# GLA phase: intra-chunk level products computed per head on half-partition operands, with the matching query buffer, score layout, zeroing and semaphore counts

A Trainium2 kernel in raw Bass, reviewed for correctness before it was run.

## The reference

~~~python
import jax, jax.numpy as jnp
from jax import lax
import numpy as np
D_MODEL = 1024
BATCH = 1
SEQ = 2048
DEPTH = 1
DEC_BATCH = 1
DEC_SEQ = 64
PAST_LEN = 512
CHUNK = 64
GLA_HEADS = 4
GLA_DK = 64
GLA_DV = 128
GLA_GATE_RANK = 16
GLA_TAU = 16.0
GLA_W = GLA_HEADS * GLA_DV
GLA_KW = GLA_HEADS * GLA_DK
SB_HEADS = 4
SB_DH = 64
SB_W = SB_HEADS * SB_DH
SB_QBLOCK = 128
SB_KBLOCK = 128
CONV_CH = 256
CONV_W = 3
MIX_W = GLA_W + SB_W + CONV_CH
D_FF = 4 * D_MODEL
LN_EPS = 1e-5
DEEPNORM_ALPHA = (2 * DEPTH) ** 0.25
DEEPNORM_BETA = (8 * DEPTH) ** -0.25
SPLITS = (GLA_KW, GLA_KW, GLA_W, GLA_W, GLA_GATE_RANK, SB_W, SB_W, SB_W, CONV_CH, CONV_CH, CONV_CH)
N_IN = GLA_KW * 2 + GLA_W * 2 + GLA_GATE_RANK + SB_W * 3 + CONV_CH * 3
kernel_name = "hymba_gla_stickbreak_shortconv_deepnorm_step"
def layer_norm(x, g, b):
    xf = x.astype(jnp.float32)
    mu = xf.mean(-1, keepdims=True)
    var = jnp.square(xf - mu).mean(-1, keepdims=True)
    return ((xf - mu) * lax.rsqrt(var + LN_EPS) * g + b).astype(x.dtype)
def split_cols(z):
    outs, idx = [], 0
    for n in SPLITS:
        outs.append(z[..., idx:idx + n])
        idx += n
    return outs
def gla_chunk(S, q, k, v, lg):
    C = q.shape[2]
    b = jnp.cumsum(lg, axis=2)
    causal = jnp.tril(jnp.ones((C, C), dtype=bool))
    diff = b[:, :, :, None, :] - b[:, :, None, :, :]
    decay = jnp.exp(jnp.where(causal[None, None, :, :, None], diff, -jnp.inf))
    att = jnp.einsum('bhtk,bhsk,bhtsk->bhts', q, k, decay)
    o = (jnp.einsum('bhtk,bhkv->bhtv', q * jnp.exp(b), S)
         + jnp.einsum('bhts,bhsv->bhtv', att, v))
    b_last = b[:, :, -1:, :]
    S_new = (jnp.exp(b_last[:, :, 0, :])[..., None] * S
             + jnp.einsum('bhsk,bhsv->bhkv', k * jnp.exp(b_last - b), v))
    return S_new, o
def gla_seq(S0, q, k, v, lg):
    B, T = q.shape[0], q.shape[1]
    C = min(CHUNK, T)
    n = T // C
    def to_blocks(a):
        return a.reshape(B, n, C, a.shape[2], a.shape[3]).transpose(1, 0, 3, 2, 4)
    S_fin, o = lax.scan(lambda S, xs: gla_chunk(S, *xs), S0,
                        (to_blocks(q), to_blocks(k), to_blocks(v), to_blocks(lg)))
    o = o.transpose(1, 0, 3, 2, 4).reshape(B, T, GLA_HEADS, GLA_DV)
    return S_fin, o
def sb_block(q, q_pos, k, v):
    B, Qb, K = q.shape[0], q.shape[1], k.shape[1]
    nb = K // SB_KBLOCK
    k_pos = jnp.arange(K, dtype=jnp.int32)
    z = jnp.einsum('bqhd,bkhd->bhqk', q, k).astype(jnp.float32) * (SB_DH ** -0.5)
    mask = k_pos[None, :] < q_pos[:, None]
    lk = jnp.where(mask, jax.nn.log_sigmoid(-z), 0.0)
    lkb = lk.reshape(B, SB_HEADS, Qb, nb, SB_KBLOCK)
    later = (jnp.arange(SB_KBLOCK)[:, None] > jnp.arange(SB_KBLOCK)[None, :]).astype(jnp.float32)
    after_in = jnp.einsum('bhqnj,js->bhqns', lkb, later, precision=lax.Precision.HIGHEST)
    bsum = lkb.sum(-1)
    suff = bsum.sum(-1, keepdims=True) - jnp.cumsum(bsum, axis=-1)
    after = (after_in + suff[..., None]).reshape(B, SB_HEADS, Qb, K)
    A = jnp.exp(jnp.where(mask, jax.nn.log_sigmoid(z) + after, -jnp.inf))
    return jnp.einsum('bhqk,bkhd->bqhd', A.astype(v.dtype), v)
def sb_attention(q, k, v, past_len):
    B, T = q.shape[0], q.shape[1]
    Qb = min(SB_QBLOCK, T)
    n = T // Qb
    outs = []
    for i in range(n):
        q_pos = past_len + i * Qb + jnp.arange(Qb, dtype=jnp.int32)
        kend = past_len + (i + 1) * Qb
        kpad = -(-kend // SB_KBLOCK) * SB_KBLOCK
        kk, vv = k[:, :kend], v[:, :kend]
        if kpad > kend:
            padw = ((0, 0), (0, kpad - kend), (0, 0), (0, 0))
            kk, vv = jnp.pad(kk, padw), jnp.pad(vv, padw)
        outs.append(sb_block(q[:, i * Qb:(i + 1) * Qb], q_pos, kk, vv))
    return jnp.concatenate(outs, axis=1).reshape(B, T, SB_W)
def short_conv(u, prev, w):
    T = u.shape[1]
    up = jnp.concatenate([prev.astype(u.dtype), u], axis=1)
    y = w[CONV_W - 1] * up[:, CONV_W - 1:CONV_W - 1 + T]
    for i in range(CONV_W - 1):
        y = y + w[i] * up[:, i:i + T]
    return y, up[:, -(CONV_W - 1):]
def token_mixer(x, w_in, w_gate_up, b_gate, gla_norm_g, conv_w, w_out,
                past_k, past_v, S0, conv_prev, past_len):
    B, T, _ = x.shape
    f32 = jnp.float32
    gq, gk, gv, gr, glow, sq, sk, sv, cb, cc, ch = split_cols(x @ w_in)
    def heads(a, h):
        return a.reshape(B, T, h, -1)
    lg = jax.nn.log_sigmoid((glow @ w_gate_up + b_gate).astype(f32)) / GLA_TAU
    S_fin, go = gla_seq(S0.astype(f32),
                        heads(gq, GLA_HEADS).astype(f32) * (GLA_DK ** -0.5),
                        heads(gk, GLA_HEADS).astype(f32),
                        heads(gv, GLA_HEADS).astype(f32),
                        heads(lg, GLA_HEADS))
    go = go * lax.rsqrt(jnp.mean(go * go, axis=-1, keepdims=True) + LN_EPS)
    go = go.reshape(B, T, GLA_W).astype(x.dtype) * gla_norm_g * jax.nn.silu(gr)
    k_new, v_new = heads(sk, SB_HEADS), heads(sv, SB_HEADS)
    if past_k is None:
        k_all, v_all = k_new, v_new
    else:
        k_all = jnp.concatenate([past_k.astype(k_new.dtype), k_new], axis=1)
        v_all = jnp.concatenate([past_v.astype(v_new.dtype), v_new], axis=1)
    so = sb_attention(heads(sq, SB_HEADS), k_all, v_all, past_len)
    cy, conv_state = short_conv(cc * ch, conv_prev, conv_w)
    co = cb * cy
    out = jnp.concatenate([go, so, co], axis=-1) @ w_out
    return out, k_new, v_new, S_fin.astype(x.dtype), conv_state
def setup_inputs(seed: int = 0) -> dict:
    key = jax.random.key(seed)
    ks = jax.random.split(key, 24)
    def nrm(k, shape, s=1.0):
        return jax.random.normal(k, shape, jnp.float32) * s
    return {
        "x_prompt": nrm(ks[0], (BATCH, SEQ, D_MODEL)),
        "x_sample": nrm(ks[1], (DEC_BATCH, DEC_SEQ, D_MODEL)),
        "cache_sb_k": nrm(ks[2], (DEPTH, DEC_BATCH, PAST_LEN, SB_HEADS, SB_DH)),
        "cache_sb_v": nrm(ks[3], (DEPTH, DEC_BATCH, PAST_LEN, SB_HEADS, SB_DH)),
        "state_gla": nrm(ks[4], (DEPTH, DEC_BATCH, GLA_HEADS, GLA_DK, GLA_DV), 2.0),
        "state_conv": nrm(ks[5], (DEPTH, DEC_BATCH, CONV_W - 1, CONV_CH)),
        "ln_in_g": 1.0 + nrm(ks[6], (D_MODEL,), 0.02),
        "ln_in_b": nrm(ks[7], (D_MODEL,), 0.02),
        "w_in": nrm(ks[8], (DEPTH, D_MODEL, N_IN), D_MODEL ** -0.5),
        "w_gate_up": nrm(ks[9], (DEPTH, GLA_GATE_RANK, GLA_KW), GLA_GATE_RANK ** -0.5),
        "b_gate": nrm(ks[10], (DEPTH, GLA_KW), 0.02),
        "gla_norm_g": 1.0 + nrm(ks[11], (DEPTH, GLA_W), 0.02),
        "conv_w": nrm(ks[12], (DEPTH, CONV_W, CONV_CH), CONV_W ** -0.5),
        "w_out": nrm(ks[13], (DEPTH, MIX_W, D_MODEL), MIX_W ** -0.5 * DEEPNORM_BETA),
        "ln1_g": 1.0 + nrm(ks[14], (DEPTH, D_MODEL), 0.02),
        "ln1_b": nrm(ks[15], (DEPTH, D_MODEL), 0.02),
        "w_up": nrm(ks[16], (DEPTH, D_MODEL, D_FF), D_MODEL ** -0.5),
        "w_down": nrm(ks[17], (DEPTH, D_FF, D_MODEL), D_FF ** -0.5 * DEEPNORM_BETA),
        "ln2_g": 1.0 + nrm(ks[18], (DEPTH, D_MODEL), 0.02),
        "ln2_b": nrm(ks[19], (DEPTH, D_MODEL), 0.02),
    }
def reference(x_prompt, x_sample, cache_sb_k, cache_sb_v, state_gla, state_conv,
              ln_in_g, ln_in_b, w_in, w_gate_up, b_gate, gla_norm_g, conv_w, w_out,
              ln1_g, ln1_b, w_up, w_down, ln2_g, ln2_b):
    def trunk(x, c_k, c_v, s_gla, s_conv):
        B = x.shape[0]
        past_len = 0 if c_k is None else c_k.shape[2]
        x = layer_norm(x, ln_in_g, ln_in_b)
        ks_, vs_, gs_, cs_ = [], [], [], []
        for l in range(DEPTH):
            if c_k is None:
                pk, pv = None, None
                S0 = jnp.zeros((B, GLA_HEADS, GLA_DK, GLA_DV), jnp.float32)
                cprev = jnp.zeros((B, CONV_W - 1, CONV_CH), x.dtype)
            else:
                pk, pv, S0, cprev = c_k[l], c_v[l], s_gla[l], s_conv[l]
            mix, kn, vn, Sf, cst = token_mixer(x, w_in[l], w_gate_up[l], b_gate[l], gla_norm_g[l],
                                               conv_w[l], w_out[l], pk, pv, S0, cprev, past_len)
            x = layer_norm(DEEPNORM_ALPHA * x + mix, ln1_g[l], ln1_b[l])
            ff = jnp.square(jax.nn.relu(x @ w_up[l])) @ w_down[l]
            x = layer_norm(DEEPNORM_ALPHA * x + ff, ln2_g[l], ln2_b[l])
            ks_.append(kn); vs_.append(vn); gs_.append(Sf); cs_.append(cst)
        return x, jnp.stack(ks_), jnp.stack(vs_), jnp.stack(gs_), jnp.stack(cs_)
    y_prompt, k_p, v_p, gla_p, conv_p = trunk(x_prompt, None, None, None, None)
    y_sample, k_s, v_s, gla_s, conv_s = trunk(x_sample, cache_sb_k, cache_sb_v, state_gla, state_conv)
    return (y_prompt, y_sample, k_p, v_p, gla_p, conv_p, k_s, v_s, gla_s, conv_s)
_drawn_inputs = setup_inputs
def setup_inputs(seed=0):
    import zlib
    import numpy as np
    out = dict(_drawn_inputs(seed))
    spreads = {}
    factors = {'cache_sb_k': 18.695,
     'b_gate': 6.314,
     'gla_norm_g': 23.69,
     'ln1_g': 2.75,
     'ln1_b': 2.758,
     'ln2_g': 8.42,
     'ln2_b': 8.247,
     'cache_sb_v': 3.32,
     'state_conv': 3.028}
    for name, (base, spread) in spreads.items():
        noise = np.random.default_rng([zlib.crc32(name.encode()), seed]).standard_normal(out[name].shape)
        drawn = base * np.exp(spread * noise) if base else spread * noise
        out[name] = __import__('jax').numpy.asarray(drawn.astype(out[name].dtype))
    for name, factor in factors.items():
        out[name] = (out[name] * factor).astype(out[name].dtype)
    return out
~~~

## The kernel before

This version passed the check below.

Parts that the change does not touch are left out, as marked.

~~~python
from contextlib import ExitStack
import numpy as np
import concourse.bass as bass
import concourse.mybir as mybir
F32 = mybir.dt.float32
F32R = mybir.dt.float32r
I32 = mybir.dt.int32
ALU = mybir.AluOpType
ACT = mybir.ActivationFunctionType
P = 128
D = 1024
KT = D // P
SEQ, DEC, PAST = 2048, 64, 512
T = SEQ + DEC
D_FF = 4 * D
HEADS, DK, DV = 4, 64, 128
CHUNK = 64
RANK = 16
TAU = 16.0
SBH, SBD = 4, 64
CONV_CH = 256
LN_EPS = 1e-5
ALPHA = 2.0 ** 0.25
MASKED = -1e30
C_GQ, C_GK, C_GV, C_GR, C_GL = 0, 256, 512, 1024, 1536
C_SQ, C_SK, C_SV, C_CB, C_CC, C_CH = 1552, 1808, 2064, 2320, 2576, 2832
Z_GQ, Z_GK, Z_GR, Z_GL, Z_SQ, Z_CB, Z_CC, Z_CH, Z_ROWS = 0, 256, 512, 1024, 1056, 1312, 1568, 1824, 2080
GROUPS = [(0, 512), (512, 512), (1024, 512), (1536, 576)]
NMAX = 576
# ... lines 30 to 34 left out
TILES = [(t, min(P, T - t)) for t in range(0, T, P)]
class Scope:
# ... lines 37 to 46 left out
    def sb(self, name, shape, dt=F32):
        return self.stack.enter_context(self.nc.sbuf_tensor(f"{self.tag}_{name}", shape, dt))
    def ps(self, name, shape):
        return self.stack.enter_context(self.nc.psum_tensor(f"{self.tag}_{name}", shape, F32))
    def sem(self, name):
        self.semaphores.append(self.nc.alloc_semaphore(f"{self.tag}_{name}"))
# ... lines 53 to 55 left out
class OutputStores:
    def __init__(self, nc):
# ... lines 58 to 61 left out
        self.rows = self.scope.sems("rows", 5)
def load_row_broadcast(eng, dst, row, sem):
    eng.dma_start(dst, row.rearrange("(o d) -> o d", o=1).to_broadcast([P, D])).then_inc(sem, 16)
NF = 4
NCH = D_FF // P // NF
PLAIN = NCH - 1
PRODUCTS = ((0, "b11", "a11"), (1, "b21", "a12"), (2, "t2", "s2"), (3, "t1", "s1"), (4, "t3", "s3"), (5, "b22", "s4"), (6, "t4", "a22"))
DOWN_UNITS = ("b11", "b21", "t2", "t1", "t3", "b22", "b12", "t4")
BLOCKS = ("a11", "a12", "a22", "s1", "s2", "s3", "s4")
# ... lines 71 to 74 left out
def phase_in(nc, a, x_tile, xn_dram, zt_dram, gv_dram, mixt_dram, ks_dram, vs_dram, wd_dram, k_p, v_p, k_s, v_s, lasting):
    WW = 528
    WSTAGE, OUTS, BANKS = 4, 6, 6
    QSCALE = DK ** -0.5
# ... lines 79 to 81 left out
    NCH = len(chunks)
    s = Scope(nc, "p1")
    with s:
# ... lines 85 to 102 left out
        S = s.sem
# ... lines 104 to 121 left out
        NT = n
# ... lines 123 to 375 left out
        def _(dve):
            dve.memset(cu[:, :, 0:2], 0.0).then_inc(conv_step, 1)
            for what, *at in order:
# ... lines 379 to 392 left out
                elif what == "norm_b":
# ... lines 394 to 397 left out
                    if j >= 2:
                        dve.wait_ge(xn_out[sl], 16 * (j // 2))
                        dve.wait_ge(turned, 2 * (j - 1))
                    dve.scalar_tensor_tensor(out=xn[:c, sl, :], in0=xs[:c, sl, :], scalar=mv[:c, sl, 0:1], in1=g_b[:c, :], op0=ALU.subtract, op1=ALU.mult).then_inc(scaled, 1)
                    dve.wait_ge(rstd_done, j + 1)
                    dve.wait_ge(scaled, j + 1)
                    dve.scalar_tensor_tensor(out=xn[:c, sl, :], in0=xn[:c, sl, :], scalar=rstd[:c, sl:sl + 1], in1=b_b[:c, :], op0=ALU.mult, op1=ALU.add).then_inc(normed, 1)
                elif what == "turn":
                    j = at[0]
# ... lines 407 to 412 left out
                elif what == "w":
# ... lines 414 to 420 left out
                    if w == 0:
                        dve.wait_ge(small_in, 48)
                        dve.tensor_scalar(gn[:], gn[:], QSCALE, None, ALU.mult).then_inc(gn_scaled, 1)
                elif what == "unit":
                    i = at[0]
# ... lines 426 to 432 left out
                    elif kind == "silu":
                        slot, h = outb[:, slot_no[i] % OUTS, :u["n"]], u["m0"] // P
                        dve.wait_ge(a_out, a_no[i])
                        dve.wait_ge(gn_scaled, 1)
                        dve.scalar_tensor_tensor(out=slot, in0=ps[:, :u["n"]], scalar=gn[:, h:h + 1], in1=slot, op0=ALU.mult, op1=ALU.mult).then_inc(d_out, 1)
                    elif kind == "ch":
                        x, o, n_step = u["x"], u["o"], conv_no[i] + 1
# ... lines 440 to 450 left out
                        for c, n, at_u in pieces(u):
                            dve.tensor_tensor(cu[:, x, at_u + 2:at_u + 2 + n], ps[:, c:c + n], cy[:, x, o + c:o + c + n], ALU.mult).then_inc(d_out, 1)
                        dve.wait_ge(d_out, d_no[i])
                        if u["g"]:
                            dve.wait_ge(d_out, d_no[max(k for k in cb_of.values() if k < i)])
                        for c, n, at_u in pieces(u):
                            y = cy[:, x, o + c:o + c + n]
                            if at_u == 514:
                                dve.wait_ge(prev_in, 32)
                            dve.tensor_scalar(y, cu[:, x, at_u + 2:at_u + 2 + n], cw[:, x, 2:3], None, ALU.mult).then_inc(conv_step, 1)
                            for w in range(2):
                                n_step += 1
                                dve.wait_ge(conv_step, n_step)
                                dve.scalar_tensor_tensor(out=y, in0=cu[:, x, at_u + w:at_u + w + n], scalar=cw[:, x, w:w + 1], in1=y,
                                                         op0=ALU.mult, op1=ALU.add).then_inc(conv_step, 1)
                            n_step += 1
                    elif kind == "cb":
# ... lines 468 to 471 left out
                        for c, cnt, _ in pieces(u):
                            dve.tensor_tensor(outb[:, slot_no[i] % OUTS, c:c + cnt], ps[:, c:c + cnt], cy[:, x, o + c:o + c + cnt], ALU.mult).then_inc(d_out, 1)
                elif what == "kturn":
                    i = at[0]
# ... lines 476 to 559 left out
        def _(pe):
            pe.wait_ge(ident_loaded, 16)
            for what, *at in order:
# ... lines 563 to 581 left out
                elif what == "unit":
# ... lines 583 to 588 left out
                    for k in range(KT):
                        if i == by_chunk[gc][0]:
                            pe.wait_ge(wlo_done, KT * gc + k + 1)
                        tok = slice(u["o"], u["o"] + u["n"])
                        hx, lx = xh[:, g % 2, k, tok], xl[:, g % 2, k, tok]
                        if "tile" in u:
                            mm = split_product(pe, ps_m[:u["n"], i % BANKS, :], hx, lx, wh[:, gc % 2, k, :512], wl[:, gc % 2, k, :512], k == 0, k == KT - 1)
                        else:
                            col = slice(u["m0"], u["m0"] + u["mw"])
                            if u["m0"] == 512:
                                pe.matmul(ps_m[:u["mw"], i % BANKS, :u["n"]], wg[:, k, :], hx, start=k == 0, stop=False)
# ... lines 600 to 603 left out
def phase_gla(nc, a, zt_dram, gv_dram, mixt_dram, lasting):
    GG = [(g * 512, 512) for g in range(SEQ // 512)] + [(SEQ, DEC)]
    NG = len(GG)
    NL = len(LEVELS)
    QSCALE = DK ** -0.5
    EX, VS = 3, 3
    BY_ROWS = 2
    s = Scope(nc, "p2")
    with s:
        ident, ones = s.sb("ident", [P, P]), s.sb("ones", [P, P])
        masks = s.sb("masks", [P, NL * 64 + P])
        starts = s.sb("starts", [P, 512])
        eps = s.sb("eps", [P, 1])
        wgu = s.sb("wgu", [2 * RANK, 256])
        bg = s.sb("bg", [P, 2])
        glow = s.sb("glow", [2 * RANK, 2, 512])
        gq, gk = s.sb("gq", [P, 2, 2, 512]), s.sb("gk", [P, 2, 2, 512])
        gy, ga = s.sb("gy", [P, 2, 512]), s.sb("ga", [P, 2, 512])
        bc = s.sb("bc", [P, 2, 2, 512])
        ex = s.sb("ex", [P, EX, 2, 512])
        att = s.sb("att", [P, 2, 2, 4, 2, P])
        eb = s.sb("eb", [P, 2, 2, 512])
        qb = s.sb("qb", [P, EX, 2, 2, 256])
        qs = s.sb("qs", [P, 2, 2, 2, 512])
        ksf = s.sb("ksf", [P, 2, 2, 512])
        gg = s.sb("gg", [P, 2, 4, 512])
        v = s.sb("v", [P, VS, 512])
        kt = s.sb("kt", [P, 2, 256])
        st = s.sb("st", [P, 3, 2, P])
        sq, rn = s.sb("sq", [P, 512]), s.sb("rn", [P, 512])
        on = s.sb("on", [P, 2, 4, P])
        ps_g = s.ps("ps_g", [P, 512])
        ps_l = s.ps("ps_l", [P, 2, 512])
        ps_k = s.ps("ps_k", [P, 512])
        ps_s = s.ps("ps_s", [P, 2, 512])
        ps_o = s.ps("ps_o", [P, 2, 512])
        S = s.sem
        gate_in, consts_in, consts_set = S("gate_in"), S("consts_in"), S("consts_set")
        group_in, gg_in = s.sems("group_in", 2), s.sems("gg_in", 2)
        v_in = s.sems("v_in", VS)
# ... lines 644 to 647 left out
        ks_arg, ks_exp, ks_done = S("ks_arg"), S("ks_exp"), S("ks_done")
        lev_arg, lev_exp, lev_mul, lev_mm, lev_put, put_a = (S(n) for n in ("lev_arg", "lev_exp", "lev_mul", "lev_mm", "lev_put", "put_a"))
        k_turned, k_out, kv_mm, st_new = S("k_turned"), S("k_out"), S("kv_mm"), S("st_new")
        inter_done, intra_done = S("inter_done"), S("intra_done")
# ... lines 652 to 654 left out
        def level_blocks(g):
            nt = max(1, GG[g][1] // P)
            found = [(li, list(range(nt))) for li in range(NL)]
            return found + [(NL, list(range(x, min(nt, x + 2)))) for x in range(0, nt, 2)]
        tiles, chunks, group_tiles = [], [], []
        for g, (t0, n) in enumerate(GG):
# ... lines 661 to 717 left out
        FIRST_STREAM = len(chunks) - 1
# ... lines 719 to 742 left out
        lev_by_no = {n: k for k, n in lev_no.items()}
        def halves(x, g, hs, n):
            y = x[:, :, :n].rearrange("p a (b two h) -> p a b two h", two=2, h=hs)
            return y[:, :, :, 0, :], y[:, :, :, 1, :]
        block = s.stack.enter_context(nc.Block())
# ... lines 748 to 786 left out
            sp.dma_start(a["gla_state_p"][0, 0].rearrange("(a two) k v -> (two k) a v", two=2), st[:, FIRST_STREAM % 2, :, :]).then_inc(st_out, 16)
            sp.dma_start(a["gla_state_s"][0, 0].rearrange("(a two) k v -> (two k) a v", two=2), st[:, (FIRST_STREAM + 1) % 2, :, :]).then_inc(st_out, 16)
            sp.wait_ge(st_out, 32)
            for q in range(2):
                sp.wait_ge(on_st[q], 16 * len([j for j in range(len(tiles)) if j % 2 == q]))
        @block.scalar
        def _(act):
            act.preload_act_table_set("natural_log_exp_and_others")
            with nc.allow_non_contiguous_dma(reason="a few values by partition"):
                act.dma_start(bg[:], a["b_gate"][0].rearrange("(a p) -> p a", p=P)).then_inc(gate_in, 16)
            for dst, src in ((starts[:], a["chunk_start"][:, :512]), (masks[:], a["level_masks"]), (ident[:], a["ident"]), (ones[:], a["ones"])):
                act.dma_start(dst, src).then_inc(consts_in, 16)
            act.wait_ge(consts_set, 5)
            act.wait_ge(gate_in, 48)
            for step, *at in order:
                if step == "gate":
                    g = at[0]
                    n = GG[g][1]
                    if g:
                        act.wait_ge(cum_done, 2 * g)
                    for p in range(2):
                        act.wait_ge(gate_mm, 2 * g + p + 1)
                        act.activation(gy[:, p, :n], ps_g[:, :n], ACT.Identity, bias=bg[:, p:p + 1]).then_inc(gate_y, 1)
                    act.wait_ge(gate_y, 2 * g + 2)
                    if g:
# ... lines 812 to 829 left out
                elif step == "level_arg" and at[1] < NL:
                    g, li = at
                    n, x = GG[g][1], lev_no[(g, li)]
                    act.wait_ge(lev_arg, 2 * (x - g + 1))
                    act.activation(ex[:, x % EX, :, :n], ex[:, x % EX, :, :n], ACT.Exp, scale=1.0 / TAU).then_inc(lev_exp, 1)
                elif step == "level_put" and at[1] < BY_ROWS:
                    g, li = at
                    n = GG[g][1]
                    b, w, nt, hs = bank_no[(g, li, 0)], min(P, n), max(1, n // P), LEVELS[li]
                    wo = w // 2
                    if g >= 2 and li == 0:
                        act.wait_ge(o_mm, tiles_before[g - 1])
                    for e in range(2):
                        act.wait_ge(lev_mm, 2 * b + e + 1)
                        dst = att[:, g % 2, e, :nt, :, :w].rearrange("p a h t -> p (a h) t")
                        for x in range(w // (2 * hs)):
                            rows = slice(2 * hs * x, 2 * hs * x + hs)
                            put = act.activation(dst[rows, :, 2 * hs * x + hs:2 * hs * x + 2 * hs],
                                                 ps_l[rows, e, :2 * nt * wo].rearrange("p (x t) -> p x t", x=2 * nt)[:, :, hs * x:hs * x + hs], ACT.Copy)
                        put.then_inc(put_a, 1)
                elif step == "turn":
                    j = at[0]
                    m = tiles[j][2]
                    act.wait_ge(k_turned, j + 1)
                    if j >= 2:
                        act.wait_ge(kv_mm, tiles[j - 2][3][-1] + 1)
                    act.activation(kt[:m, j % 2, :], ps_k[:m, 0:256], ACT.Copy).then_inc(k_out, 1)
# ... lines 857 to 864 left out
                    j = at[0]
                    m = tiles[j][2]
                    act.wait_ge(n_mm, j + 1)
                    if j:
                        act.wait_ge(o_norm, j)
                    act.activation(rn[:, :4 * m], ps_g[:, :4 * m], ACT.Ln, scale=QSCALE * QSCALE / DV, bias=eps[:, :]).then_inc(n_ln, 1)
                    act.wait_ge(n_ln, j + 1)
                    act.activation(rn[:, :4 * m], rn[:, :4 * m], ACT.Exp, scale=-0.5).then_inc(n_exp, 1)
        @block.vector
        def _(dve):
            dve.memset(eps[:], LN_EPS).then_inc(consts_set, 1)
            dve.memset(st[:, 0, :, :], 0.0).then_inc(consts_set, 1)
            dve.memset(att[:], 0.0).then_inc(consts_set, 1)
            dve.wait_ge(consts_in, 64)
            for step, *at in order:
                if step == "gate_sum":
                    g = at[0]
                    n, q = GG[g][1], g % 2
                    dve.wait_ge(gate_ln, g + 1)
                    dve.scalar_tensor_tensor(out=gy[:, :, :n], in0=gy[:, :, :n], scalar=0.0, in1=ga[:, :, :n], op0=ALU.min, op1=ALU.subtract)\
                       .then_inc(gate_l, 1)
                    dve.wait_ge(gate_l, g + 1)
                    for p in range(2):
                        dve.tensor_tensor_scan(bc[:, q, p, :n], starts[:, :n], gy[:, p, :n], 0.0, ALU.mult, ALU.add).then_inc(cum_done, 1)
                    dve.wait_ge(cum_done, 2 * g + 2)
                    b4 = bc[:, q, :, :n].rearrange("p a (c t) -> p a c t", t=CHUNK)
                    k4 = ksf[:, q, :, :n].rearrange("p a (c t) -> p a c t", t=CHUNK)
                    if g >= 2:
                        dve.wait_ge(k_turned, tiles_before[g - 1])
                    dve.tensor_tensor(k4, b4[:, :, :, CHUNK - 1:CHUNK].to_broadcast([P, 2, n // CHUNK, CHUNK]), b4, ALU.subtract).then_inc(ks_arg, 1)
                elif step == "decay":
                    g = at[0]
                    n, q = GG[g][1], g % 2
                    dve.wait_ge(eb_done, g + 1)
                    if g >= 2:
                        dve.wait_ge(o_mm, tiles_before[g - 1])
                    dve.wait_ge(group_in[q], 48 * (g // 2 + 1))
                    dve.wait_ge(consts_set, 5)
                    for e in range(2):
                        r = slice(64 * e, 64 * e + 64)
                        dve.tensor_tensor(qs[r, q, :, e, :n], eb[r, q, :, :n], gq[r, q, :, :n], ALU.mult).then_inc(qs_done, 1)
                    dve.wait_ge(ks_exp, g + 1)
                    dve.tensor_tensor(ksf[:, q, :, :n], ksf[:, q, :, :n], gk[:, q, :, :n], ALU.mult).then_inc(ks_done, 1)
                elif step == "level_arg" and at[1] < NL:
                    g, li = at
                    n, x, q = GG[g][1], lev_no[(g, li)], g % 2
                    hs = LEVELS[li]
                    b1, b2 = halves(bc[:, q], g, hs, n)
                    e1, e2 = halves(ex[:, x % EX], g, hs, n)
                    cut = b1[:, :, :, hs - 1:hs].to_broadcast([P, 2, n // (2 * hs), hs])
                    if x >= EX:
                        dve.wait_ge(lev_mm, last_bank[lev_by_no[x - EX]])
                    dve.tensor_tensor(e1, cut, b1, ALU.subtract).then_inc(lev_arg, 1)
                    dve.tensor_tensor(e2, b2, cut, ALU.subtract).then_inc(lev_arg, 1)
                elif step == "level_mul" and at[1] < NL:
                    g, li = at
                    n, x, q = GG[g][1], lev_no[(g, li)], g % 2
                    hs = LEVELS[li]
                    dve.wait_ge(lev_exp, x - g + 1)
                    e1, e2 = halves(ex[:, x % EX], g, hs, n)
                    k1, _ = halves(gk[:, q], g, hs, n)
                    _, q2 = halves(gq[:, q], g, hs, n)
                    dve.tensor_tensor(e1, e1, k1, ALU.mult).then_inc(lev_mul, 1)
                    dve.wait_ge(consts_set, 5)
                    if x >= EX:
                        dve.wait_ge(lev_mm, last_bank[lev_by_no[x - EX]])
                    for e in range(2):
                        r = slice(64 * e, 64 * e + 64)
                        dve.tensor_tensor(qb[r, x % EX, :, e, :n // 2].rearrange("p a (b h) -> p a b h", h=hs), e2[r], q2[r], ALU.mult).then_inc(lev_mul, 1)
                elif step == "level_put" and at[1] >= BY_ROWS:
                    g, li = at
                    n = GG[g][1]
                    if g >= 2 and li == BY_ROWS:
                        dve.wait_ge(o_mm, tiles_before[g - 1])
                    for (lj, ts) in level_blocks(g):
                        if lj != li:
                            continue
                        b, w, nt = bank_no[(g, li, ts[0])], min(P, n), len(ts)
                        for e in range(2):
                            dve.wait_ge(lev_mm, 2 * b + e + 1)
                            if li == NL and e == 0:
                                dve.wait_ge(lev_put, put_no[2 * b - 1][1])
                            if li < NL:
                                dst = att[:w, g % 2, e, ts[0]:ts[0] + nt, :, :w].rearrange("p a h t -> p (a h) t")
                                hs, wo = LEVELS[li], w // 2
                                nb = w // (2 * hs)
                                for_pairs = dst.rearrange("p x (b two h) -> p x b two h", two=2, h=hs)[:, :, :, 1, :]
                                data = ps_l[:w, e, :2 * nt * wo].rearrange("p (x b h) -> p x b h", x=2 * nt, h=hs)
                                mk = masks[:w, 64 * li:64 * li + wo].bitcast(I32).rearrange("p (b h) -> p b h", h=hs).unsqueeze(1).to_broadcast([w, 2 * nt, nb, hs])
                            else:
                                for_pairs = att[:w, g % 2, :, ts[0]:ts[0] + nt, e, :w]
                                data = ps_l[:w, e, :2 * nt * w].rearrange("p (x a t) -> p x a t", x=2, a=nt)
                                mk = masks[:w, 64 * NL:64 * NL + w].bitcast(I32).unsqueeze(1).unsqueeze(1).to_broadcast([w, 2, nt, w])
                            dve.copy_predicated(for_pairs, mk, data).then_inc(lev_put, 1)
                elif step == "state":
                    c = at[0]
                    ct, x = chunks[c]
                    g, i, m, cs = tiles[ct]
                    q, end = g % 2, i * P + x * CHUNK + CHUNK - 1
                    dve.wait_ge(kv_mm, c + 1)
                    dve.wait_ge(consts_set, 5)
                    if c == FIRST_STREAM:
                        dve.wait_ge(st_in, 16)
                    if c:
                        dve.wait_ge(st_new, c)
                        pt, px = chunks[c - 1]
                        if px == len(tiles[pt][3]) - 1:
                            dve.wait_ge(o_mm, pt + 1)
                        else:
                            dve.wait_ge(inter_done, inter_no[c - 1])
                    for p in range(2):
                        ins = dve.scalar_tensor_tensor(out=st[:, (c + 1) % 2, p, :], in0=st[:, before(c), p, :], scalar=eb[:, q, p, end:end + 1],
                                                       in1=ps_s[:, c % 2, P * p:P * p + P], op0=ALU.mult, op1=ALU.add)
                    ins.then_inc(st_new, 1)
                elif step == "norm":
# ... lines 980 to 986 left out
                    dve.tensor_tensor(on[:, j % 2, :, :m], ps_o[:, j % 2, :4 * m].rearrange("p (h t) -> p h t", h=4),
                                      rn[:, :4 * m].rearrange("p (h t) -> p h t", h=4), ALU.mult).then_inc(o_norm, 1)
                    dve.wait_ge(o_norm, j + 1)
                    dve.tensor_tensor(on[:, j % 2, :, :m], on[:, j % 2, :, :m], gg[:, q, :, i * P:i * P + m], ALU.mult).then_inc(o_gate, 1)
        @block.tensor
        def _(pe):
            pe.wait_ge(gate_in, 48)
            gates_seen = tiles_seen = 0
            for step, *at in order:
                if step == "gate":
# ... lines 997 to 999 left out
                    for p in range(2):
                        if gates_seen:
                            pe.wait_ge(gate_y, gates_seen)
                        if tiles_seen:
                            pe.wait_ge(n_ln, tiles_seen)
                        pe.matmul(ps_g[:, :n], wgu[:, P * p:P * p + P], glow[:, g % 2, :n], start=True, stop=True).then_inc(gate_mm, 1)
                        gates_seen += 1
                elif step == "level_product":
                    g, li = at
                    x = lev_no[(g, li)]
                    w = min(P, GG[g][1])
                    if li < NL:
                        pe.wait_ge(lev_mul, 3 * (x - g + 1))
                    for (lj, ts) in level_blocks(g):
                        if lj != li:
                            continue
                        b = bank_no[(g, li, ts[0])]
                        for e in range(2):
                            if b:
                                pe.wait_ge(*put_no[2 * b - 2 + e])
                            for n, t in enumerate(ts):
                                cols = slice(t * P, t * P + w)
                                if li < NL:
                                    wo = w // 2
                                    mm = pe.matmul(ps_l[:w, e, n * w:n * w + w], ex[:, x % EX, e, cols], qb[:, x % EX, e, :, t * wo:t * wo + wo],
                                                   start=n == 0, stop=n == len(ts) - 1, skip_group_check=True)
                                    continue
                                r = slice(64 * e, 64 * e + 64)
                                for pr in range(2):
                                    at_ = (pr * len(ts) + n) * w
                                    mm = pe.matmul(ps_l[:w, e, at_:at_ + w], gk[r, g % 2, pr, cols], gq[r, g % 2, pr, cols],
                                                   start=n + pr == 0, stop=n + pr == len(ts), skip_group_check=True)
                            mm.then_inc(lev_mm, 1)
                elif step == "turn":
                    j = at[0]
                    g, i, m, cs = tiles[j]
                    pe.wait_ge(consts_in, 64)
                    pe.wait_ge(ks_done, g + 1)
                    if j:
                        pe.wait_ge(k_out, j)
# ... lines 1040 to 1042 left out
                elif step == "kv":
# ... lines 1044 to 1047 left out
                    for x, c in enumerate(cs):
                        r = slice(64 * x, 64 * x + 64)
                        if c >= 2:
                            pe.wait_ge(st_new, c - 1)
                        for p in range(2):
                            for e in range(2):
                                h = 2 * p + e
                                mm = pe.matmul(ps_s[64 * e:64 * e + 64, c % 2, P * p:P * p + P], kt[r, j % 2, 64 * h:64 * h + 64],
                                               v[r, j % VS, P * h:P * h + P], start=True, stop=True, skip_group_check=True)
                        mm.then_inc(kv_mm, 1)
                elif step == "intra":
# ... lines 1059 to 1065 left out
                    for h in range(HEADS):
                        mm = pe.matmul(ps_o[:, j % 2, h * m:h * m + m], v[:m, j % VS, P * h:P * h + P], att[:m, g % 2, h // 2, i, h % 2, :m],
                                       start=h == 0, stop=False, skip_group_check=True)
                    if m == 64:
                        mm.then_inc(intra_done, 1)
                        pe.wait_ge(intra_done, 1)
                elif step == "inter":
                    c = at[0]
                    j, x = chunks[c]
                    g, i, m, cs = tiles[j]
                    q = g % 2
                    pe.wait_ge(qs_done, 2 * (g + 1))
                    if c == FIRST_STREAM:
                        pe.wait_ge(st_in, 16)
                    elif c:
                        pe.wait_ge(st_new, c)
                    else:
                        pe.wait_ge(consts_set, 5)
                    cols = slice(i * P + x * CHUNK, i * P + x * CHUNK + CHUNK)
                    for pr in range(2):
                        mm = pe.matmul(ps_o[:, j % 2, 2 * m * pr:2 * m * pr + 2 * m].rearrange("p (e t) -> p e t", e=2)[:, :, x * CHUNK:x * CHUNK + CHUNK],
                                       st[:, before(c), pr, :], qs[:, q, pr, :, cols], start=False, stop=x == len(cs) - 1 and pr == 1, skip_group_check=True)
                    mm.then_inc(o_mm if x == len(cs) - 1 else inter_done, 1)
                elif step == "squares":
                    j = at[0]
                    m = tiles[j][2]
                    pe.wait_ge(sq_done, j + 1)
                    pe.wait_ge(gate_y, gates_seen)
                    if j:
                        pe.wait_ge(n_ln, j)
                    pe.matmul(ps_g[:, :4 * m], ones[:, :], sq[:, :4 * m], start=True, stop=True).then_inc(n_mm, 1)
                    tiles_seen = j + 1
        @block.gpsimd
        def _(pool):
            pool.memset(qs[:], 0.0).then_inc(consts_set, 1)
            pool.memset(qb[:], 0.0).then_inc(consts_set, 1)
def phase_tail(nc, a, zt_dram, mixt_dram, xn_dram, ks_dram, vs_dram, wd_dram, wp_dram, y_tile, lasting):
    BF16 = mybir.dt.bfloat16
    WRING, WSTG, DB = 4, 2, 5
    SIG, KEEP, AW = 2, 3, 3
    SCALE = SBD ** -0.5
    KEYS = SEQ + PAST + DEC
    NG = len(GROUPS)
    s = Scope(nc, "p3")
    with s:
        ident = s.sb("ident", [P, P])
        g_b, b_b = s.sb("g_b", [P, D]), s.sb("b_b", [P, D])
        xh = s.sb("xh", [P, KT, NMAX], F32R)
# ... lines 1114 to 1137 left out
        S = s.sem
# ... lines 1139 to 1233 left out
        def out_steps(g):
            steps = [("mix", g, k) for k in (0, 1, 2, 3, 6, 7)]
            for kh in range(2):
                if kh:
                    at_ = len(steps) - len(gtiles[g])
                    steps[at_:at_] = [("mix_load", g, 4), ("mix_load", g, 5)]
                    steps[-1:-1] = [("mix", g, 4), ("mix", g, 5)]
                us = []
# ... lines 1242 to 1305 left out
        MIX_AT = {k: x for x, k in enumerate((0, 1, 2, 3, 6, 7, 4, 5))}
# ... lines 1307 to 1454 left out
        def source_of(block):
            half, cols = {"a11": (0, 0), "s2": (0, 0), "a21": (0, 256), "s1": (0, 256), "a12": (2, 0), "s4": (2, 0), "a22": (2, 256)}.get(block, (None, None))
            return ytmp[:, :, :] if block == "s3" else y[:, half:half + 2, cols:cols + 256]
        def lows_of(g, c, block):
            return split_no[(g, c)][2] + blocks_of(c).index(block) + 1
# ... lines 1460 to 1500 left out
        PREP_STORES = 16 * (1 + SBH)
# ... lines 1502 to 1504 left out
        def _(sp):
# ... lines 1506 to 1508 left out
            for what, *at in order:
                if what == "w_load":
# ... lines 1511 to 1514 left out
                    kind, *w = wunits[u]
                    dst = stage(n)
                    if kind == "up":
                        c0 = (w[0] * NF + w[1]) * P
                        sp.dma_start(dst.rearrange("p (k f) -> p k f", k=KT),
                                     a["w_up"][0].rearrange("(k p) f -> p k f", p=P)[:, :, c0:c0 + P]).then_inc(w_loaded[n % WSTG], 16)
                    else:
                        x, h, q = w
                        r0 = 4 * x + 2 * q
                        sp.dma_start(dst.rearrange("p (f n) -> p f n", f=2),
                                     a["w_out"][0].rearrange("(f p) n -> p f n", p=P)[:, r0:r0 + 2, 512 * h:512 * h + 512]).then_inc(w_loaded[n % WSTG], 16)
                elif what == "w" and home[at[0]] == at[0]:
# ... lines 1527 to 1599 left out
                elif what == "v_load":
                    u = at[0]
                    un = units[u]
                    nt, m = (1, DEC) if un["chunk"] == 5 else (4, P)
                    if u >= 2:
                        sp.wait_ge(av_done, units[u - 2]["item1"])
                    sp.dma_start(vv[:m, u % 2, :nt, :].bitcast(F32),
                                 vs_dram[heads[un["head"]]["h"], :m, 4 * un["chunk"]:4 * un["chunk"] + nt, :]).then_inc(v_in[u % 2], 16)
                elif what == "o_out":
                    j = at[0]
# ... lines 1610 to 1714 left out
        def _(dve):
# ... lines 1716 to 1720 left out
            def add_product(d, bank, g, h, ti, scale):
# ... lines 1722 to 1726 left out
                acc = res[:c, res_at(g, ti), 512 * h:512 * h + 512]
                dve.scalar_tensor_tensor(out=acc, in0=acc, scalar=scale, in1=ps_d[:c, bank, :], op0=ALU.mult, op1=ALU.add).then_inc(d_free, 1)
            def layer_norm(step, g, ti):
                n, rows = ln_no[(step, g, ti)]
# ... lines 1731 to 1741 left out
                dve.wait_ge(rows_in, 32 * rows)
                dve.scalar_tensor_tensor(out=acc, in0=acc, scalar=mv[:c, 0:1], in1=g_b[:c, :], op0=ALU.subtract, op1=ALU.mult).then_inc(scaled, 1)
                dve.wait_ge(rstd_done, n + 1)
                dve.wait_ge(scaled, n + 1)
                dve.scalar_tensor_tensor(out=acc, in0=acc, scalar=rstd[:c, :], in1=b_b[:c, :], op0=ALU.mult, op1=ALU.add).then_inc(ln_done, 1)
            for what, *at in order:
                if what == "w" and home[at[0]] == at[0]:
# ... lines 1749 to 1842 left out
                elif what == "scan":
# ... lines 1844 to 1856 left out
                    dve.tensor_tensor_scan(keep[:m, n % KEEP, 512 - w:513][:, ::-1], tg[:m, n % SIG, 512 - w:513][:, ::-1],
                                           zero[:m, :].to_broadcast([m, w + 1]), start, ALU.mult, ALU.add).then_inc(scan_done, 1)
                elif what == "mul" and at[0] % 2 == 0:
                    n = at[0]
# ... lines 1861 to 1864 left out
                    if u >= AW:
                        dve.wait_ge(a_mm, a_no[("turn", units[u - AW]["item1"] - 1)] + 1)
                    dve.tensor_tensor(aw[:m, u % AW, i, :w], sg[:m, n % SIG, :w], keep[:m, n % KEEP, 513 - w:513], ALU.mult).then_inc(a_dve, 1)
                elif what == "lo":
                    k = at[0]
# ... lines 1870 to 1880 left out
        def _(pool):
            pool.memset(power[:], -0.5).then_inc(power_set, 1)
            pool.wait_ge(power_set, 1)
            for what, *at in order:
# ... lines 1885 to 1891 left out
                if what == "mul" and at[0] % 2:
# ... lines 1893 to 1897 left out
                    if u >= AW:
                        pool.wait_ge(a_mm, a_no[("turn", units[u - AW]["item1"] - 1)] + 1)
                    pool.tensor_tensor(aw[:m, u % AW, i, :w], sg[:m, n % SIG, :w], keep[:m, n % KEEP, 513 - w:513], ALU.mult).then_inc(a_pool, 1)
        @block.tensor
        def _(pe):
            pe.wait_ge(consts_in, 32)
            pe.wait_ge(consts_done, 2)
            for what, *at in order:
# ... lines 1906 to 2007 left out
                elif what == "z":
# ... lines 2009 to 2018 left out
                    pe.matmul(ps_z[:m, :w], qh[:, qs, o:o + m], kk[:, u % 2, :w], start=not un["diag"], stop=False, skip_group_check=True)
                    pe.matmul(ps_z[:m, :w], ql[:, qs, o:o + m], kk[:, u % 2, :w], start=False, stop=True, skip_group_check=True).then_inc(z_done, 1)
                elif what == "turn":
                    k = at[0]
# ... lines 2023 to 2047 left out
def build_program(nc, a):
    def dram(name, shape):
        return nc.dram_tensor(name, shape, F32, kind="Internal").ap()
# ... lines 2051 to 2074 left out
OUTPUTS = {
# ... lines 2076 to 2104 left out
LEVELS = (32, 16, 8, 4, 2, 1)
def kernel(**inputs):
# ... lines 2107 to 2110 left out
    for name, value in {**inputs, **shape_constants()}.items():
        value = np.ascontiguousarray(value)
        arrays[f"in_{name}"] = value
        aps[name] = nc.dram_tensor(f"in_{name}", value.shape, mybir.dt.from_np(value.dtype), kind="ExternalInput").ap()
    for name, shape in OUTPUTS.items():
        aps[name] = nc.dram_tensor(f"out_{name}", shape, F32, kind="ExternalOutput").ap()
# ... lines 2117 to 2120 left out
~~~

## The change

The level products of the gated linear attention used a block-diagonal query buffer `qb`, half of it zeros, so that one full-height matmul gave both heads of a pair. The new version stores `qb` densely and multiplies each head on its own 64 partitions, one matmul per pair and tile. This halves `qb`, removes its memset and merges the two masked vector multiplies into one. PSUM bank `e` now holds head `e` of both pairs, as the diagonal product already did. The zeroing of `att` moves to GpSimd, and the counts of `consts_set` and `lev_mul` follow.

~~~diff
--- before.py
+++ after.py
@@ -622,9 +622,9 @@
         bc = s.sb("bc", [P, 2, 2, 512])
         ex = s.sb("ex", [P, EX, 2, 512])
         att = s.sb("att", [P, 2, 2, 4, 2, P])
         eb = s.sb("eb", [P, 2, 2, 512])
-        qb = s.sb("qb", [P, EX, 2, 2, 256])
+        qb = s.sb("qb", [P, EX, 2, 256])
         qs = s.sb("qs", [P, 2, 2, 2, 512])
         ksf = s.sb("ksf", [P, 2, 2, 512])
         gg = s.sb("gg", [P, 2, 4, 512])
         v = s.sb("v", [P, VS, 512])
@@ -795,9 +795,9 @@
             with nc.allow_non_contiguous_dma(reason="a few values by partition"):
                 act.dma_start(bg[:], a["b_gate"][0].rearrange("(a p) -> p a", p=P)).then_inc(gate_in, 16)
             for dst, src in ((starts[:], a["chunk_start"][:, :512]), (masks[:], a["level_masks"]), (ident[:], a["ident"]), (ones[:], a["ones"])):
                 act.dma_start(dst, src).then_inc(consts_in, 16)
-            act.wait_ge(consts_set, 5)
+            act.wait_ge(consts_set, 4)
             act.wait_ge(gate_in, 48)
             for step, *at in order:
                 if step == "gate":
                     g = at[0]
@@ -840,9 +840,9 @@
                     if g >= 2 and li == 0:
                         act.wait_ge(o_mm, tiles_before[g - 1])
                     for e in range(2):
                         act.wait_ge(lev_mm, 2 * b + e + 1)
-                        dst = att[:, g % 2, e, :nt, :, :w].rearrange("p a h t -> p (a h) t")
+                        dst = att[:, g % 2, :, :nt, e, :w].rearrange("p a n t -> p (a n) t")
                         for x in range(w // (2 * hs)):
                             rows = slice(2 * hs * x, 2 * hs * x + hs)
                             put = act.activation(dst[rows, :, 2 * hs * x + hs:2 * hs * x + 2 * hs],
                                                  ps_l[rows, e, :2 * nt * wo].rearrange("p (x t) -> p x t", x=2 * nt)[:, :, hs * x:hs * x + hs], ACT.Copy)
@@ -873,10 +873,10 @@
         @block.vector
         def _(dve):
             dve.memset(eps[:], LN_EPS).then_inc(consts_set, 1)
             dve.memset(st[:, 0, :, :], 0.0).then_inc(consts_set, 1)
-            dve.memset(att[:], 0.0).then_inc(consts_set, 1)
             dve.wait_ge(consts_in, 64)
+            dve.wait_ge(consts_set, 4)
             for step, *at in order:
                 if step == "gate_sum":
                     g = at[0]
                     n, q = GG[g][1], g % 2
@@ -898,9 +898,9 @@
                     dve.wait_ge(eb_done, g + 1)
                     if g >= 2:
                         dve.wait_ge(o_mm, tiles_before[g - 1])
                     dve.wait_ge(group_in[q], 48 * (g // 2 + 1))
-                    dve.wait_ge(consts_set, 5)
+                    dve.wait_ge(consts_set, 4)
                     for e in range(2):
                         r = slice(64 * e, 64 * e + 64)
                         dve.tensor_tensor(qs[r, q, :, e, :n], eb[r, q, :, :n], gq[r, q, :, :n], ALU.mult).then_inc(qs_done, 1)
                     dve.wait_ge(ks_exp, g + 1)
@@ -924,14 +924,11 @@
                     e1, e2 = halves(ex[:, x % EX], g, hs, n)
                     k1, _ = halves(gk[:, q], g, hs, n)
                     _, q2 = halves(gq[:, q], g, hs, n)
                     dve.tensor_tensor(e1, e1, k1, ALU.mult).then_inc(lev_mul, 1)
-                    dve.wait_ge(consts_set, 5)
                     if x >= EX:
                         dve.wait_ge(lev_mm, last_bank[lev_by_no[x - EX]])
-                    for e in range(2):
-                        r = slice(64 * e, 64 * e + 64)
-                        dve.tensor_tensor(qb[r, x % EX, :, e, :n // 2].rearrange("p a (b h) -> p a b h", h=hs), e2[r], q2[r], ALU.mult).then_inc(lev_mul, 1)
+                    dve.tensor_tensor(qb[:, x % EX, :, :n // 2].rearrange("p a (b h) -> p a b h", h=hs), e2, q2, ALU.mult).then_inc(lev_mul, 1)
                 elif step == "level_put" and at[1] >= BY_ROWS:
                     g, li = at
                     n = GG[g][1]
                     if g >= 2 and li == BY_ROWS:
@@ -944,9 +941,9 @@
                             dve.wait_ge(lev_mm, 2 * b + e + 1)
                             if li == NL and e == 0:
                                 dve.wait_ge(lev_put, put_no[2 * b - 1][1])
                             if li < NL:
-                                dst = att[:w, g % 2, e, ts[0]:ts[0] + nt, :, :w].rearrange("p a h t -> p (a h) t")
+                                dst = att[:w, g % 2, :, ts[0]:ts[0] + nt, e, :w].rearrange("p a n t -> p (a n) t")
                                 hs, wo = LEVELS[li], w // 2
                                 nb = w // (2 * hs)
                                 for_pairs = dst.rearrange("p x (b two h) -> p x b two h", two=2, h=hs)[:, :, :, 1, :]
                                 data = ps_l[:w, e, :2 * nt * wo].rearrange("p (x b h) -> p x b h", x=2 * nt, h=hs)
@@ -961,9 +958,9 @@
                     ct, x = chunks[c]
                     g, i, m, cs = tiles[ct]
                     q, end = g % 2, i * P + x * CHUNK + CHUNK - 1
                     dve.wait_ge(kv_mm, c + 1)
-                    dve.wait_ge(consts_set, 5)
+                    dve.wait_ge(consts_set, 4)
                     if c == FIRST_STREAM:
                         dve.wait_ge(st_in, 16)
                     if c:
                         dve.wait_ge(st_new, c)
@@ -1008,24 +1005,26 @@
                     g, li = at
                     x = lev_no[(g, li)]
                     w = min(P, GG[g][1])
                     if li < NL:
-                        pe.wait_ge(lev_mul, 3 * (x - g + 1))
+                        pe.wait_ge(lev_mul, 2 * (x - g + 1))
                     for (lj, ts) in level_blocks(g):
                         if lj != li:
                             continue
                         b = bank_no[(g, li, ts[0])]
                         for e in range(2):
                             if b:
                                 pe.wait_ge(*put_no[2 * b - 2 + e])
+                            r = slice(64 * e, 64 * e + 64)
                             for n, t in enumerate(ts):
                                 cols = slice(t * P, t * P + w)
                                 if li < NL:
                                     wo = w // 2
-                                    mm = pe.matmul(ps_l[:w, e, n * w:n * w + w], ex[:, x % EX, e, cols], qb[:, x % EX, e, :, t * wo:t * wo + wo],
-                                                   start=n == 0, stop=n == len(ts) - 1, skip_group_check=True)
+                                    for pr in range(2):
+                                        at_ = (pr * len(ts) + n) * wo
+                                        mm = pe.matmul(ps_l[:w, e, at_:at_ + wo], ex[r, x % EX, pr, cols], qb[r, x % EX, pr, t * wo:t * wo + wo],
+                                                       start=n + pr == 0, stop=n + pr == len(ts), skip_group_check=True)
                                     continue
-                                r = slice(64 * e, 64 * e + 64)
                                 for pr in range(2):
                                     at_ = (pr * len(ts) + n) * w
                                     mm = pe.matmul(ps_l[:w, e, at_:at_ + w], gk[r, g % 2, pr, cols], gq[r, g % 2, pr, cols],
                                                    start=n + pr == 0, stop=n + pr == len(ts), skip_group_check=True)
@@ -1079,9 +1078,9 @@
                         pe.wait_ge(st_in, 16)
                     elif c:
                         pe.wait_ge(st_new, c)
                     else:
-                        pe.wait_ge(consts_set, 5)
+                        pe.wait_ge(consts_set, 4)
                     cols = slice(i * P + x * CHUNK, i * P + x * CHUNK + CHUNK)
                     for pr in range(2):
                         mm = pe.matmul(ps_o[:, j % 2, 2 * m * pr:2 * m * pr + 2 * m].rearrange("p (e t) -> p e t", e=2)[:, :, x * CHUNK:x * CHUNK + CHUNK],
                                        st[:, before(c), pr, :], qs[:, q, pr, :, cols], start=False, stop=x == len(cs) - 1 and pr == 1, skip_group_check=True)
@@ -1096,10 +1095,10 @@
                     pe.matmul(ps_g[:, :4 * m], ones[:, :], sq[:, :4 * m], start=True, stop=True).then_inc(n_mm, 1)
                     tiles_seen = j + 1
         @block.gpsimd
         def _(pool):
+            pool.memset(att[:], 0.0).then_inc(consts_set, 1)
             pool.memset(qs[:], 0.0).then_inc(consts_set, 1)
-            pool.memset(qb[:], 0.0).then_inc(consts_set, 1)
 def phase_tail(nc, a, zt_dram, mixt_dram, xn_dram, ks_dram, vs_dram, wd_dram, wp_dram, y_tile, lasting):
     BF16 = mybir.dt.bfloat16
     WRING, WSTG, DB = 4, 2, 5
     SIG, KEEP, AW = 2, 3, 3
~~~

## The check

The check is the build for the chip, then a run in the instruction-level simulator with its race detector on. The run must end, and the outputs must be finite and agree with the reference within bounds. The ways it can end:

A. it passes
B. a data race: two accesses to the same memory (SBUF, PSUM or DRAM) that nothing orders, a PSUM bank conflict among them
C. a semaphore race: a wait that different increments can meet, or an increment or clear that is not ordered with a wait and can change what the wait sees
D. deadlock or hang: instructions wait on each other for ever, whether the build finds the cycle, the simulator stops, or the run times out
E. NaN or inf turns up in an output or on the way
F. wrong values: finite, but they differ from the reference by more than the check allows
G. a read of memory that was never written or still holds another tile's data, or an access out of bounds
H. the build refuses the kernel: no space, an operand or instruction that the hardware rules do not allow, or a check of the builder such as low-precision accumulation
I. the chip stops the program with an error

## The review, before the run

**Layout of the scores.** This is the riskiest part. PE writes `at_ = (pr * len(ts) + n) * wo` into bank `e`, so a bank is ordered (pair, tile, column). Both readers take `2 * nt` blocks from it, and their target is `att[..., :, tiles, e, :w]` flattened as `(a n)`. That is the same order. `intra` reads `att[:m, g % 2, h // 2, i, h % 2, :m]`, so pair and head agree. With nt = 4 and wo = 64, the columns used are 2·4·64 = 512, exactly one bank.

**The flattening itself.** In `att`, the pair step is 4·2·128 = 1024 and the tile step is 256. With nt = 4, 4·256 = 1024, so the merge is uniform. In the 64-token group nt = 1, and the merge joins [1024, 2] with [256, 1]. That is well defined only if `rearrange` ignores the step of a size-one dimension. A strict merge would refuse it. The old `(a h)` merge never met this case, because its size-one dimension was the outer one and 256 = 2·128. No shown line closes this.

**Operands.** `ex[r, ..., pr, cols]` and `qb[r, ..., pr, ...]` both start at partition 0 or 64, as `gk` and `gq` do in the unchanged diagonal product. Row half `e` always writes bank `e`, so two row tiles never share a bank. The zeros of the old `qb` only removed the other head, so the sums are the same.

**PSUM flags.** `start=n + pr == 0` is true once, on the first matmul issued into the bank. Later ones find clear bits in their own columns and overwrite. `stop` falls on n = len − 1, pr = 1. Every column that the puts read is written.

**Uninitialised reads.** `qb[:, x % EX, :, :n // 2]` is written on all partitions before PE reads it. For the last group that is 32 columns, and PE reads 0:32. Losing the memset is therefore safe. `ex` is covered by both halves in `level_arg`.

**`lev_mul`.** It now gets two increments per level, and PE waits for `2 * (x - g + 1)`. The index agrees with the `lev_exp` wait of `x - g + 1`. A stale factor of 3 in an omitted line would stall. The natural guard for reloading `gq` and `gk` is `lev_mm`, which already follows `lev_mul`.

**`consts_set`.** DVE gives two (`eps`, `st`) and GpSimd two (`att`, `qs`), four in all. The waits shown in ACT, DVE decay, DVE state and PE inter all say 4. GpSimd waits on nothing, so the new wait at the head of DVE cannot close a cycle.

**Zeroing of `att`.** GpSimd writes it. ACT waits `consts_set` 4 before its loop and DVE does the same. PE reads `att` only after their puts, so the order carries over.

**Reuse of `qb` and `ex`.** `lev_mm` at `last_bank[lev_by_no[x - EX]]` still precedes the overwrite of the slot.

**Put against put.** Levels of the same `e` are chained: PE waits `put_no[2 * b - 2 + e]`, then the next put waits `lev_mm`. At the handover from ACT (level 1) to DVE (level 2), ACT's `e = 1` put can overlap DVE's `e = 0` put. Their bytes are disjoint, but they now interleave in stripes of 128 elements, where before each pair was one contiguous range. Only a detector that compares bounding ranges would object. The diagonal level's extra wait on `lev_put` remains harmless.

**Operand form.** The single `qb` multiply has three free dimensions, like the `e1` multiply. Its inputs both start at partition 0. SBUF use falls.

The place that deserves the least trust is the `(a n)` flattening when nt = 1. After it come the interleaved puts at the ACT/DVE handover.

A 0.81, B 0.05, C 0.01, D 0.04, E 0.01, F 0.03, G 0.01, H 0.04, I 0.00.

Forecast: A.

## The result

The version passed the check. It also gave the right result on a Trainium2 chip.

## Which parts matter

Each of these was run through the same check:

- the change without its part at lines 844 to 879 (from `dst = att[:, g % 2, e, :nt, :, :w].rearrange("p a h t -> p (a h) t")`) of the kernel before: failed with a data race ("RaceCondition: Single-core race (core 0) / WRITE(p2_att) without proper synchronization with prior op WRITE(p2_att) which is Pool instruction #498, but this WRITE is only synchronized with Pool instructions through #497. / Prior Instruction I-9788 :  PL Memset out=[dt.float32@p2_att_set:[[4096, 128], [1, 4096]]] mode=Const constant=0  update:S[p2_consts_set]++1")
- the change without its part at lines 902 to 933 (from `dve.wait_ge(consts_set, 5)`) of the kernel before: was refused by the build ("IndexError: too many indices for AP: access pattern is 4-dimensional, but 5 were indexed /   line 2119, in kernel: build_program(nc, aps) /   line 2075, in build_program: phase_gla(nc, a, zt_dram, gv_dram, mixt_dram, lasting)")
- the change without its part at lines 1024 to 1101 (from `mm = pe.matmul(ps_l[:w, e, n * w:n * w + w], ex[:, x % EX, e, cols], q`) of the kernel before: was refused by the build ("IndexError: too many indices for AP: access pattern is 4-dimensional, but 5 were indexed /   line 2115, in kernel: build_program(nc, aps) /   line 2071, in build_program: phase_gla(nc, a, zt_dram, gv_dram, mixt_dram, lasting)")

## Why

**Zeroing of `att`, and `consts_set`.** After the change GpSimd writes the zeros: `pool.memset(att[:], 0.0).then_inc(consts_set, 1)`. The increments are two from DVE (`eps`, `st`) and two from GpSimd (`att`, `qs`), four in all. Every shown wait asks for 4, so none passes until all four writes are done. ACT waits before its loop and DVE now does so too, so every put into `att` follows the memset. PE reads `att` in `intra`, after the puts.

A run with a part left out tests this place. It kept the DVE memset of `att`, had no new DVE wait, and kept ACT's old target. It failed with a data race on `p2_att`, and the prior write named is the GpSimd memset. The likeliest other write is the DVE memset, which nothing orders against GpSimd. That version also has five increments against waits for 4, so such a wait no longer proves that all the writes are done. The message does not name the second instruction.

**`qb` as four dimensions.** The buffer is now `[P, EX, 2, 256]`, so its writer and reader must change with it. Leaving out either the multiply's part or the product's part was refused with "too many indices for AP: access pattern is 4-dimensional, but 5 were indexed". The new multiply fills all 128 partitions and columns `:n // 2`. PE reads columns `t * wo:t * wo + wo` in that range, so the missing memset leaves no unwritten read.

**Score layout.** PE places a block at `at_ = (pr * len(ts) + n) * wo` in bank `e`. Both readers flatten the target as `(a n)`, pair then tile. `intra` reads `att[:m, g % 2, h // 2, i, h % 2, :m]`, pair then head. With four tiles and `wo` = 64 this uses 2·4·64 = 512 columns, one bank. If one engine kept the old target, scores of its levels would land under the wrong head or tile, and if nothing stopped the run first the values would be finite and wrong. No run isolates that: the version with ACT's old target stopped at the race first.

**The merge with one tile.** The last group has 64 tokens, so `nt` is 1 and `(a n)` joins a size-one dimension. The build accepted it and the values agreed.

**PSUM.** `start=n + pr == 0` holds only for the first matmul of each round of matmuls into the bank. Later ones of the round write other columns, where the bits are clear. PE waits `put_no[2 * b - 2 + e]` before it writes bank `e` again. Row half `e` always goes to bank `e`.

**`lev_mul`.** Each level gives two increments: `e1`, then `qb`. Five groups of six levels give 60, and the last wait is 2·30 = 60. A factor of 3 left behind would ask for 90 and never be met (not run).

**Handover from ACT to DVE.** ACT's put for `e = 1` may overlap DVE's first put for `e = 0` of the next level. Their bytes are disjoint, in alternating stripes of 128 elements, and the detector raised nothing. The pass does not show whether the two really overlapped in time.

**Not settled.** Whether the head-of-loop DVE wait is needed by itself was not run alone; the decay step carries its own wait for 4, and the order of steps is not printed. Whether the change is faster is not shown either.

## On a chip

This version also gave the right result on a Trainium2 chip, so the agreement of its values does not rest on the simulator alone. The PSUM page of the Trainium skill says that writes from different row tiles into one bank and quadrant at the same time collide, and that nothing in the hardware prevents it. In the level products the code avoids this, because row half `e` writes only bank `e` of `ps_l`.

## The review in hindsight

The forecast of A was right. What decided it was following the new block order from end to end: PE's `at_`, the `(a n)` targets on both engines, and the index in `intra`. The counts were then closed with numbers, four for `consts_set` and two per level for `lev_mul`.

The review gave the least trust to the flattening with `nt = 1`, and said that no shown line closed it. The build closed it: the merge was accepted. Its second doubt, the interleaved puts at the handover, was described correctly as disjoint bytes, and the detector did not object.

The section on zeroing `att` names the ordering that one of the runs with a part left out breaks. It does not say what would happen if the old DVE memset remained beside the new one, though nothing in the forecast depended on that. No real flaw in the reasoning shows.

## What to carry to other kernels

When a memset moves to another engine, remove the old one, recount the semaphore's increments, and see that every engine writing the buffer waits for the full total. Here a version that kept the old memset, with its extra increment, lacked the new wait and kept ACT's old target failed with a data race on that buffer. When a buffer loses a dimension, change its writer and its reader together: each half left behind was refused by the build. When blocks in a PSUM bank are reordered, check the producer's offset, every copy out and the final reader in one pass, and keep each row tile in its own bank.
